# A change to a kernel

A Trainium2 kernel in raw Bass. Each change is traced through the code before it is run; then its result is given, and at the end why.

## The inputs

From the reference program:

~~~python
D_MODEL = 1024
BATCH = 1
SEQ = 512
DEPTH = 1
N_META = 16
CHUNK = 64
N_PAD = CHUNK - N_META
GLA_HEADS = 4
GLA_DK = 128
GLA_DV = 256
GLA_KEY = GLA_HEADS * GLA_DK
GLA_VAL = GLA_HEADS * GLA_DV
GATE_RANK = 16
GATE_TAU = 16.0
SSM_WIDTH = D_MODEL
SSM_GROUP = 16
SSM_GROUPS = SSM_WIDTH // SSM_GROUP
SSM_STATE = 64
D_FF = 4 * D_MODEL
EPS = 1e-6
Q_END = GLA_KEY
K_END = Q_END + GLA_KEY
V_END = K_END + GLA_VAL
R_END = V_END + GLA_VAL
A_END = R_END + GATE_RANK
U_END = A_END + SSM_WIDTH
G1_END = U_END + D_MODEL
IN_WIDTH = G1_END + D_MODEL
N_HEADS = 8
QK_NOPE_DIM = 64
QK_ROPE_DIM = 32
V_HEAD_DIM = 64
Q_LORA_RANK = 384
KV_LORA_RANK = 256
ROPE_BASE = 10000.0
Q_BLOCK = 128
QK_DIM = QK_NOPE_DIM + QK_ROPE_DIM
ATTN_WIDTH = N_HEADS * V_HEAD_DIM
CONV_CHANNELS = 512
CONV_KERNEL = 31
N_GROUPS = 4
EXPERTS_PER_GROUP = 8
TOP_K_IN_GROUP = 2
D_EXPERT = 128
IN_COLS = Q_LORA_RANK + KV_LORA_RANK + QK_ROPE_DIM + 2 * CONV_CHANNELS + 2 * D_MODEL
def setup_inputs(seed=0):
    out = dict(first_inputs(seed))
    for name, value in second_inputs(seed + 1).items():
        if name != "x":
            out[name + "_2"] = value
    return out
def setup_inputs(seed=0):
    import zlib
    import numpy as np
    out = dict(_drawn_inputs(seed))
    spreads = {}
    factors = {'a_re': 8.0,
     'b_re': 3.301,
     'b_im': 3.365,
     'c_re': 3.314,
     'c_im': 3.359,
     'b_glu': 4.515,
     'ada_b_2': 5.447,
     'norm1_g_2': 8.0,
     'norm2_g_2': 8.0,
     'q_norm_g_2': 8.0,
     'w_uq_2': 4.716,
     'kv_norm_g_2': 8.0,
     'conv_b_2': 8.0,
     'conv_ln_g_2': 8.0,
     'conv_ln_b_2': 8.0,
     'router_group_b_2': 8.0,
     'router_expert_b_2': 8.0,
     'final_norm_g_2': 2.754}
    for name, (base, spread) in spreads.items():
        noise = np.random.default_rng([zlib.crc32(name.encode()), seed]).standard_normal(out[name].shape)
        drawn = base * np.exp(spread * noise) if base else spread * noise
        out[name] = __import__('jax').numpy.asarray(drawn.astype(out[name].dtype))
    for name, factor in factors.items():
        out[name] = (out[name] * factor).astype(out[name].dtype)
    return out
~~~

## The kernel

This version passes the check below. Parts that the changes do not touch are left out, as marked.

~~~python
from contextlib import ExitStack
import math
import numpy as np
import concourse.bass as bass
from concourse import mybir
F32 = mybir.dt.float32
I32 = mybir.dt.int32
U32 = mybir.dt.uint32
F32R = mybir.dt.float32r
BF16 = mybir.dt.bfloat16
ALU = mybir.AluOpType
ACT = mybir.ActivationFunctionType
# ... lines 13 to 36 left out
PLAN = ([("k", i) for i in range(2)] + [("v", i) for i in range(4)] + [("q", i) for i in range(2)]
        + [("u", i) for i in range(4)] + [("r", i) for i in range(4)] + [("zg", i) for i in range(4)]
        + [("zs", 0), ("zs", 1)] + [("og", i) for i in range(4)])
for _j in range(4):
    PLAN += [("glua", _j), ("glub", _j)] + ([("zs", _j + 1)] if _j in (1, 2) else [])
PLAN += [("wo", i) for i in range(4)]
_a = 0
for _h in range(2):
    for _i in range(16):
        PLAN.append(("f1", 8 * _h + _i) if _i < 8 else ("f2", 8 * _h + _i - 8))
        if _i % 4 != 3:
            PLAN.append(("ada", _a))
            _a += 1
PLAN += [("cin", i) for i in range(4)] + [("lat", i) for i in range(3)]
PLAN += [("ga", i) for i in range(4)] + [("gc", i) for i in range(4)]
PLAN += [("uq", 0), ("uq", 1), ("kv", 0), ("oa", 0), ("oa", 1), ("oc", 0), ("oc", 1)] + [("wo2", i) for i in range(4)]
NU = len(PLAN)
# ... lines 54 to 66 left out
SPL = [n for n in range(NU) if PLAN[n][0] not in WHOLE]
ORDER = {n: k for k, n in enumerate(SPL)}
UNIT = {p: n for n, p in enumerate(PLAN)}
POOL_LOW = {UNIT[p] for p in [("zg", i) for i in range(4)] + [("zs", 0), ("zs", 1)] + [("cin", 3)]
# ... lines 71 to 88 left out
    def wait_ge(self, sem, value):
        if value > self.met.get(sem.name, 0):
            self.g.wait_ge(sem, value)
            self.met[sem.name] = value
# ... lines 93 to 100 left out
        before = self.tenant.get(i)
# ... lines 102 to 110 left out
    def at(self, *tile):
        return self.banks[self.place[tile]][:, :]
def program(nc, W, wmoe, mcst, vecs, cst, xT, wal, wgu, bc, rw, posr, posc, xslot, yslot, prep, bbar, ushuf, yshuf, out):
    ctx = ExitStack()
    with ctx:
# ... lines 116 to 141 left out
        def at(*name):
            if not counted:
                return values.get(name, (pe_done, 0))
            return values[name]
# ... lines 146 to 207 left out
        X, nrm, Z = tile("x", 4096, 8, 512), tile("norm_tmp", 8192, 4, 512), tile("z", 10240, 8, 512)
        rs, x2 = nrm[:, 3, :], tile("x_square", 36872, 512)
        rx, z4 = small[:, 16:20], small[:, 20:24]
# ... lines 211 to 240 left out
        OHL, OHT = nrm[:, 3, :].rearrange("p (m s) -> p m s", m=4), con("reset")[:, 0:512]
# ... lines 242 to 259 left out
        TK, TC = (slice(0, 256), slice(256, 512)), (slice(0, 2), slice(2, 4))
# ... lines 261 to 295 left out
        def tensor(g):
# ... lines 297 to 343 left out
            halves = [(n, xnh[:, :, lo:hi], xnl[:, :, lo:hi]) for n, (lo, hi) in enumerate(HALVES)]
# ... lines 345 to 347 left out
            for k in range(8):
                p.wait_ge(*at("sq", k))
                mm(ba, ones, sq[:, k % 4, 0:512], k == 0, k == 7)
                mm(bb[:, 0:16], ones, sq[:, k % 4, 512:NT], k == 0, k == 7).then_inc(*p.sig(("ms", 0), ("ms", 1), ("summed", k)))
# ... lines 352 to 355 left out
            for h, (lo, hi) in enumerate(HALVES):
                b = fresh("alow", h)[0:16, 0:hi - lo]
                p.wait_ge(*at("wal"))
                for k in range(8):
                    t = three(b, walh[:, k, :], wall[:, k, :], xnh[:, k, lo:hi], xnl[:, k, lo:hi], k == 0, k == 7)
                t.then_inc(*p.sig(("alow", h)))
                banks.close("alow", h)
            for half in range(2):
                for kg in range(2):
                    n = UNIT["v", 2 * half + kg]
                    wh, wl = weights(n, 4, 2048)
                    p.wait_ge(*at("low", n))
                    for m in range(5):
                        lo, hi = (16 + 128 * m, 144 + 128 * m) if m < 4 else (0, 16)
                        b = fresh("v", half, m) if kg == 0 else banks.at("v", half, m)
                        b = b if m < 4 else b[0:16, :]
                        for k in range(4):
                            t = three(b, xnh[:, 4 * kg + k, lo:hi], xnl[:, 4 * kg + k, lo:hi], wh[:, k, :], wl[:, k, :],
                                      kg == 0 and k == 0, kg == 1 and k == 3)
                        t.then_inc(*p.sig(("v", half, m), ("used", n)))
                        if kg:
                            banks.close("v", half, m)
                if half == 0:
                    p.wait_ge(*at("a_low"))
                    p.wait_ge(wgu_landed, 16)
                    for h in range(4):
                        for z, (lo, hi) in enumerate(HALVES):
                            b = fresh("gate", h, z)[:, 0:hi - lo]
                            mm(b, wgut[0:16, 128 * h:128 * h + 128], alow[0:16, lo:hi], True, True).then_inc(*p.sig(("gate", h, z)))
# ... lines 385 to 528 left out
            def sum_by_token(name, x, k=7, first=0):
                b = fresh(name) if k == first else banks.at(name)
                p.wait_ge(*at(name, "square", k))
                for m in range(4):
                    t = mm(b[:, m:m + 1], x[:, 128 * m:128 * m + 128], ones[:, 0:1], k == first and m == 0, k == 7)
                t.then_inc(*p.sig((name,), (name, "summed", k)))
# ... lines 535 to 543 left out
            def sum_half(name, z, x, first=True, last=True):
                b = fresh(name, z) if first else banks.at(name, z)
                for m in range(2):
                    t = mm(b[:, m:m + 1], x[:, 128 * m:128 * m + 128], ones[:, 0:1], first and m == 0, last)
                t.then_inc(*p.sig((name, z)))
                if last:
                    banks.close(name, z)
            def spread_half(name, z):
                b = fresh(name, "scale", z)
                p.wait_ge(*at("inverse", name, z))
                for m in range(2):
                    t = mm(b[:, 128 * m:128 * m + 128], rt4[:, 2 * z + m:2 * z + m + 1].to_broadcast([128, 128]), ident, True, True)
                t.then_inc(*p.sig((name, "scale", z)))
                banks.close(name, "scale", z)
            def in_halves(name, xh, xl, rows, beside):
                for z in range(2):
                    for i in range(2):
# ... lines 561 to 564 left out
                        for k in range(8):
                            p.wait_ge(*at(rows, k, z))
                            for j in range(2):
                                m = slice(128 * j, 128 * j + 128)
                                t = three(grown[j], wh[:, k, m], wl[:, k, m], xh[:, k, TK[z]], xl[:, k, TK[z]], k == 0, k == 7)
# ... lines 570 to 577 left out
            sum_by_token("mix_post", nrm[:, 2, :], first=7)
# ... lines 579 to 588 left out
            for hf in range(2):
                for i in range(16 - 2 * hf):
                    if i < 8:
                        n = 8 * hf + i
                        linear("f1", n, [(0, hh, hl)], each="h_split", after=column)
                        if (hf, i) == (1, 0):
                            b = fresh("ffn_pre")
                            p.wait_ge(*at("ffn_pre", "x_summed", 7))
                            for m in range(4):
                                t = mm(b[:, m:m + 1], x2[:, 128 * m:128 * m + 128], ones[:, 0:1], m == 0, m == 3)
                            t.then_inc(*p.sig(("ffn_pre",)))
                            banks.close("ffn_pre")
                        if (hf, i) == (1, 7):
                            p.end("end", "f1", "pe")
                    else:
                        c, kg = (i - 8) // 2, (i - 8) % 2
                        n = UNIT["f2", 8 * hf + i - 8]
                        wh, wl = weights(n, 8, 2048)
                        p.wait_ge(*at("low", n))
                        p.wait_ge(*at("f_split", 16 * hf + 8 * kg + 7))
                        for j in range(2):
                            b = fresh("f2", hf, 2 * c + j) if kg == 0 else banks.at("f2", hf, 2 * c + j)
                            for k in range(8):
                                t = three(b, wh[:, k, 128 * j:128 * j + 128], wl[:, k, 128 * j:128 * j + 128],
                                          fh[:, 8 * kg + k, :], fl[:, 8 * kg + k, :], kg == 0 and k == 0, kg == 1 and k == 7)
                                if k == 7:
                                    t.then_inc(*p.sig(("f2", hf, 2 * c + j), ("used", n), ("f_read", hf)))
                                if column:
                                    column(8 * j + k)
                            if kg:
                                banks.close("f2", hf, 2 * c + j)
                    n = UNIT["f1", 8 * hf + i] if i < 8 else UNIT["f2", 8 * hf + i - 8]
                    column = None
                    if PLAN[n + 1][0] == "ada" and PLAN[n + 1][1] % 8 == 7:
                        p.wait_ge(*at("ada_sum", PLAN[n + 1][1]))
                        column = modulation(PLAN[n + 1][1] // 8)
            def row_sum(k, z):
                p.wait_ge(*at("attn_pre", "square", k, z))
                sum_half("attn_pre", z, mt[:, k, TK[z]], k == 0, k == 7)
            for z in range(2):
                for kg in range(2):
                    n = UNIT["f2", 14 + kg]
                    wh, wl = weights(n, 8, 2048)
                    p.wait_ge(*at("low", n))
                    if (z, kg) == (1, 0):
                        p.wait_ge(*at("ada_sum", 23))
                        column = modulation(2)
                    for j in range(2):
                        b = fresh("f2", 1, 6 + j, z) if kg == 0 else banks.at("f2", 1, 6 + j, z)
                        for k in range(8):
                            t = three(b[:, 0:256], wh[:, k, 128 * j:128 * j + 128], wl[:, k, 128 * j:128 * j + 128],
                                      fh[:, 8 * kg + k, TK[z]], fl[:, 8 * kg + k, TK[z]], kg == 0 and k == 0, kg == 1 and k == 7)
                            if k == 7:
# ... lines 642 to 665 stand in the diff
                if (z, i, k) == (0, 1, 7):
                    row_sum(7, 1)
                    spread_half("attn_pre", 1)
            hb = [(0, hh2, hl2)]
            in_halves("cin", hh2, hl2, "h2_split", second_half)
            for i in range(2, 4):
                linear("cin", i, hb)
            for i in range(3):
                linear("lat", i, hb)
                if i == 0:
                    lent["conv"] = banks.take("conv")[1]
            linear("ga", 0, hb)
            sqs = [acc[:, 0, :], acc[:, 1, :], nrm[:, 0, :], nrm[:, 1, :], nrm[:, 2, :]]
            for name, lo, n in (("q_ms", 0, 3), ("kv_ms", 3, 2)):
                b = fresh(name)
                p.wait_ge(*at("lat_square", 4))
                for k in range(lo, lo + n):
                    t = mm(b, ones, sqs[k], k == lo, k == lo + n - 1)
                t.then_inc(*p.sig((name,)))
                banks.close(name)
            for i in range(1, 4):
                linear("ga", i, hb)
            for i in range(4):
                linear("gc", i, hb)
            p.end("end", "gates", "pe")
            for i in range(2):
                p.wait_ge(*at("lat_split", 2))
                linear("uq", i, [(0, qlh, qll)], 3, 1536)
            nkv = UNIT["kv", 0]
            wh, wl = weights(nkv, 2, 2048)
            p.wait_ge(*at("low", nkv))
            p.wait_ge(*at("lat_split", 4))
            for j in range(4):
                b = fresh("kh", j)
                for k in range(2):
                    t = three(b, wh[:, k, 128 * j:128 * j + 128], wl[:, k, 128 * j:128 * j + 128], kvh[:, k, :], kvl[:, k, :], k == 0, k == 1)
                t.then_inc(*p.sig(("kh", j)))
                banks.close("kh", j)
            p.end("end", "heads", "pe")
            def scores(h):
                p.wait_ge(*at("kh_ready"))
                p.wait_ge(*at("nope_ready"))
                p.wait_ge(*at("rope_ready"))
                p.wait_ge(*at("kpe_ready"))
                for m in range(4):
                    b = fresh("s", h, m)
                    mm(b, QH[0:96, h, 128 * m:128 * m + 128], KH[0:96, h, :], True, True).then_inc(*p.sig(("s", h, m), ("scored", h)))
# ... lines 713 to 748 left out
            for pr in range(4):
# ... lines 750 to 754 left out
                if pr == 1:
                    b = fresh("conv_var")
                    p.wait_ge(*at("conv_square"))
                    for c in range(4):
                        t = mm(b, ones, nrm[:, c, :], c == 0, c == 3)
# ... lines 760 to 784 left out
            sum_by_token("moe_pre", nrm[:, 2, :], first=7)
# ... lines 786 to 904 left out
        def scalar(g):
# ... lines 906 to 911 left out
            def next_high(name, i):
                k = ORDER[UNIT[name, i]] + 1
                if k < len(SPL):
                    high(SPL[k])
# ... lines 916 to 932 left out
            for k in range(8):
                a.wait_ge(x_landed[k // 2], 16)
                if k > 3:
                    a.wait_ge(*at("summed", k - 4))
# ... lines 937 to 970 left out
            for h in range(4):
                for z, (lo, hi) in enumerate(HALVES):
                    a.wait_ge(*at("gate", h, z))
                    g.activation(e1[:, h, lo:hi], banks.at("gate", h, z)[:, 0:hi - lo], ACT.Abs, bias=bg[:, h:h + 1]).then_inc(*a.sig(("gate_abs", h, z)))
# ... lines 975 to 1123 left out
            def mixed_high(lo):
                for k in range(lo, lo + 4):
# ... lines 1126 to 1172 left out
            def square(name, k, x):
                if k > 2:
                    a.wait_ge(*at(name, "summed", k - 3))
                g.activation(nrm[:, k % 3, :], x, ACT.Square).then_inc(*a.sig((name, "square", k)))
            def square_half(name, j, z, x):
                a.wait_ge(*(at(name, "added", j - 2, z) if (name, j) in (("mix_post", 6), ("mix_post", 7)) else at(name, "added", j - 2)))
                g.activation(nrm[:, j % 2, TK[z]], x, ACT.Square).then_inc(*a.sig((name, "to_add", j, z)))
            def square_to_add(name, j, x):
                if j > 2:
                    a.wait_ge(*at(name, "added", j - 2))
                g.activation(nrm[:, 2, :] if j == 0 else nrm[:, j % 2, :], x, ACT.Square).then_inc(*a.sig((name, "to_add", j)))
# ... lines 1184 to 1191 left out
            a.wait_ge(*at("end", "glu", "pe"))
            a.wait_ge(*at("end", "glu", "dve"))
            g.activation(cact, vec("c_2"), ACT.Sigmoid).then_inc(*a.sig(("c_sig",)))
            for i in range(4):
                next_high("wo", i)
                if i == 3:
                    root_table()
                for j in (2 * i, 2 * i + 1):
                    b = banks.at("wo", j, 0)
                    a.wait_ge(*at("wo", j, 0))
                    square_to_add("mix_post", j, b)
                    g.activation(Z[:, j, :], b, ACT.Copy).then_inc(*a.sig(("free", "wo", j, 0), ("wo_out", j)))
            root_by_token("mix_post")
            next_high("f1", 0)
            a.wait_ge(*at("end", "wo", "pe"))
            for k in range(8):
                a.wait_ge(*at("ffn_pre", "x", k))
                g.activation(hh[:, k, :], X[:, k, :], ACT.Identity, scale=vec("g_ffn_pre")[:, k:k + 1]).then_inc(*a.sig(("h_high", k)))
            for hf in range(2):
                for i in range(8):
                    if hf or i:
                        next_high("f1", 8 * hf + i)
                    for j in (2 * (8 * hf + i), 2 * (8 * hf + i) + 1):
                        z = j % 2
                        a.wait_ge(*at("relu", j))
                        if hf:
                            a.wait_ge(*at("f_read", 0))
                        g.activation(fh[:, j % 16, :], nrm[:, 2 * z, :], ACT.Square).then_inc(*a.sig(("f_high", j)))
                for i in range(8 - hf):
                    next_high("f2", 8 * hf + i)
                    if i % 2 == 0:
                        continue
                    for j in (i - 1, i):
                        if hf == 0:
                            if j == 0:
                                a.wait_ge(*at("ffn_pre", "x_summed", 7))
                            a.wait_ge(*at("f2", 0, j))
                            g.activation(Z[:, j, :], banks.at("f2", 0, j), ACT.Copy).then_inc(*a.sig(("free", "f2", 0, j), ("f2_half", j)))
                        else:
                            a.wait_ge(*at("f2_out", j))
                            square_to_add("ffn_post", j, Z[:, j, :])
                    if hf and i == 5:
                        root_table()
            def last_square(j, z):
                a.wait_ge(*at("f2_out", j, z))
                square_half("ffn_post", j, z, Z[:, j, TK[z]])
# ... lines 1238 to 1245 stand in the diff
            def h_high(k, z):
                a.wait_ge(*at("h2_value", k, z))
                g.activation(hh2[:, k, TK[z]], mt[:, k, TK[z]], ACT.Identity, bias=ada[0][:, k:k + 1]).then_inc(*a.sig(("h2_high", k, z)))
            def conv_rows(i, z):
                for j in (2 * i, 2 * i + 1):
                    a.wait_ge(*at("cin", j, z))
                    g.activation(CA[:, j, TK[z]], banks.at("cin", j, z)[:, 0:256], ACT.Copy).then_inc(*a.sig(("free", "cin", j, z), ("cin_out", j)))
# ... lines 1253 to 1269 stand in the diff
            for k in range(8):
                h_high(k, 1)
            conv_rows(1, 0)
            next_high("cin", 1)
            conv_rows(0, 1)
            conv_rows(1, 1)
            next_high("cin", 2)
            def conv_gate(i):
                for j in (2 * i, 2 * i + 1):
                    a.wait_ge(*at("cin", j, 0))
                    a.wait_ge(*at("conv_zero"))
                    g.activation(CU[:, j - 4, 30:542], banks.at("cin", j, 0), ACT.Sigmoid).then_inc(*a.sig(("free", "cin", j, 0), ("cin_out", j)))
            a.wait_ge(*at("angles"))
            g.activation(TR[:, 1, :], TR[:, 2, :], ACT.Sin).then_inc(*a.sig(("sin",)))
            g.activation(TR[:, 0, :], TR[:, 2, :], ACT.Abs).then_inc(*a.sig(("cos_abs",)))
            a.wait_ge(*at("cos_angle"))
            g.activation(TR[:, 0, :], TR[:, 0, :], ACT.Sin).then_inc(*a.sig(("cos",)))
            conv_gate(2)
            next_high("cin", 3)
            conv_gate(3)
            for i in range(3):
                next_high("lat", i)
                for j in (2 * i, 2 * i + 1):
                    if j < 5:
                        a.wait_ge(*at("lat", j, 0))
                        g.activation(LAT[:, j, :], banks.at("lat", j, 0), ACT.Copy).then_inc(*a.sig(("free", "lat", j, 0), ("lat_out", j)))
            sqs = [acc[:, 0, :], acc[:, 1, :], nrm[:, 0, :], nrm[:, 1, :], nrm[:, 2, :]]
            for k in range(5):
                a.wait_ge(*at("lat_out", k))
                g.activation(sqs[k], LAT[:, k, :], ACT.Square).then_inc(*a.sig(("lat_square", k)))
            next_high("ga", 0)
            sigmoids("ga", 0, lambda j: GA[:, j, :])
            next_high("ga", 1)
            root(("q_ms",), rs, 384, 512)
            next_high("ga", 2)
            sigmoids("ga", 1, lambda j: GA[:, j, :])
            for name, lo, n, h in (("q_ms", 0, 3, qlh), ("kv_ms", 3, 2, kvh)):
                if lo:
                    next_high("ga", 3)
                    a.wait_ge(*at("lat_value", 2))
                    root((name,), rs, 256, 512)
                    sigmoids("ga", 2, lambda j: GA[:, j, :])
                for k in range(n):
                    a.wait_ge(*at("lat_value", lo + k))
                    g.activation(h[:, k, :], LAT[:, lo + k, :], ACT.Copy).then_inc(*a.sig(("lat_high", lo + k)))
            sigmoids("ga", 3, lambda j: GA[:, j, :])
# ... lines 1316 to 1351 left out
            for h in range(8):
# ... lines 1353 to 1358 left out
                if h == 1:
                    for c in range(4):
                        a.wait_ge(*at("conv_centred", c))
                        g.activation(nrm[:, c, :], CO[:, c, :], ACT.Square).then_inc(*a.sig(("conv_square",)))
# ... lines 1363 to 1369 left out
            for c in range(4):
# ... lines 1371 to 1373 left out
                g.activation(nrm[:, c % 3, :], CO[:, c, :], ACT.Sigmoid).then_inc(*a.sig(("conv_sig", c)))
# ... lines 1375 to 1487 left out
        def low(t, g, n):
            t.wait_ge(*at("high", n))
            hi = wst[:, side(n), 0, :].bitcast(F32)
            g.tensor_tensor(wst[:, side(n), 1, :], ringt[:, n % RING, :], hi, SUB).then_inc(*t.sig(("low", n), ("released", n)))
        def vector(g):
            v = Tally(g, dve_done, values)
            def next_low(name, i):
                k = ORDER[UNIT[name, i]] + 1
                if k < len(SPL) and SPL[k] not in POOL_LOW:
                    low(v, g, SPL[k])
# ... lines 1498 to 1518 left out
            def alow_out():
                for h, (lo, hi) in enumerate(HALVES):
                    v.wait_ge(*at("alow", h))
                    g.tensor_copy(alow[0:16, lo:hi], banks.at("alow", h)[0:16, 0:hi - lo]).then_inc(*v.sig(("free", "alow", h), ("a_low",)))
# ... lines 1523 to 1596 left out
            next_low("k", 0)
# ... lines 1598 to 1616 left out
            next_low("k", 1)
# ... lines 1618 to 1622 left out
            next_low("v", 0)
            for cb in range(4):
                turns(cb)
            next_low("v", 1)
# ... lines 1627 to 1629 left out
            for h in range(4):
                for z, (lo, hi) in enumerate(HALVES):
                    v.wait_ge(*at("gate_abs", h, z))
                    g.tensor_scalar(LA[:, h, lo:hi], banks.at("gate", h, z)[:, 0:hi - lo], bg[:, h:h + 1], 0.0, ADD, ALU.min).then_inc(
                        *v.sig(("free", "gate", h, z)))
            next_low("v", 2)
# ... lines 1636 to 1640 left out
            next_low("v", 3)
# ... lines 1642 to 1679 left out
            next_low("q", 0)
            weights_out(3)
            next_low("q", 1)
# ... lines 1683 to 1720 left out
            next_low("u", 0)
            weights_out(5)
            for h in range(4):
# ... lines 1724 to 1732 left out
                if h < 3:
                    next_low("u", h + 1)
                else:
                    next_low("r", 0)
# ... lines 1737 to 1845 left out
            for cb in range(8):
# ... lines 1847 to 1852 left out
                if cb in (0, 2):
                    next_low("r", 1 + cb // 2)
# ... lines 1855 to 1871 left out
            next_low("zs", 1)
            for i in range(4):
                next_low("og", i)
# ... lines 1875 to 1879 left out
            for i in range(4):
                next_low("glua", i)
# ... lines 1882 to 1886 left out
                next_low("glub", i)
# ... lines 1888 to 1896 left out
                if i in (1, 2):
                    next_low("zs", i + 1)
            v.end("end", "glu", "dve")
            def sums(name, j):
                if j:
                    v.wait_ge(*at(name, "to_add", j))
                    g.tensor_tensor(nrm[:, 2, :], nrm[:, 2, :], nrm[:, j % 2, :], ADD).then_inc(*v.sig((name, "added", j), (name, "square", j)))
                    v.wait_ge(*v.own())
            def sums_half(name, j, z):
                if j:
                    v.wait_ge(*at(name, "to_add", j, z))
                    g.tensor_tensor(nrm[:, 2, TK[z]], nrm[:, 2, TK[z]], nrm[:, j % 2, TK[z]], ADD).then_inc(
                        *v.sig((name, "added", j, z), (name, "square", 7, z)))
                    v.wait_ge(*v.own())
            def inverse_half(name, z, times=None):
                v.wait_ge(*at("root", name, z))
                g.reciprocal(rt4[:, TC[z]], rt4[:, TC[z]]).then_inc(*v.sig(*([] if times is not None else [("inverse", name, z)])))
                if times is not None:
                    v.wait_ge(*v.own())
                    g.tensor_tensor(rt4[:, TC[z]], rt4[:, TC[z]], times[:, TC[z]], MUL).then_inc(*v.sig(("inverse", name, z)))
            def residual_half(name, after, z, gain, then=None, beside=None):
                scale = banks.at(after, "scale", z)[:, 0:256]
                v.wait_ge(*at(after, "scale", z))
                for k in range(10):
                    if k < 8:
# ... lines 1922 to 1926 left out
                        g.scalar_tensor_tensor(out=Z[:, k, TK[z]], in0=Z[:, k, TK[z]], scalar=gain[:, k:k + 1], in1=scale, op0=MUL, op1=MUL).then_inc(
                            *v.sig((name, "z", k, z), ("free", after, "scale", z)))
                        if k % 2 == 0:
                            v.wait_ge(*v.own())
                            g.tensor_tensor(X[:, k, TK[z]], X[:, k, TK[z]], Z[:, k, TK[z]], ADD).then_inc(*v.sig((name, "x", k, z)))
# ... lines 1932 to 1950 left out
                        v.wait_ge(res_landed[1], 16)
                    if k < 8:
                        if name == "ffn_pre":
                            v.wait_ge(*at("wo_out", k))
                        g.scalar_tensor_tensor(out=Z[:, k, :], in0=Z[:, k, :], scalar=gain[:, k:k + 1], in1=scale, op0=MUL, op1=MUL).then_inc(
                            *v.sig((name, "z", k), ("free", after, "scale")))
                        if k % 2 == 0:
                            v.wait_ge(*v.own())
                            g.tensor_tensor(X[:, k, :], X[:, k, :], Z[:, k, :], ADD).then_inc(*v.sig((name, "x", k)))
                    if then and k > 1:
                        then(k - 2)
            def split_h(k):
                if k == 0:
                    v.wait_ge(*at("end", "wo", "pe"))
                v.wait_ge(*at("h_high", k))
                g.scalar_tensor_tensor(out=hl[:, k, :], in0=X[:, k, :], scalar=vec("g_ffn_pre")[:, k:k + 1], in1=hh[:, k, :].bitcast(F32),
                                       op0=MUL, op1=SUB).then_inc(*v.sig(("h_split", k)))
            for i in range(4):
                next_low("wo", i)
                for j in (2 * i, 2 * i + 1):
                    sums("mix_post", j)
            residual("ffn_pre", "mix_post", vec("g_mix_post"), split_h)
            v.wait_ge(*at("c_sig"))
            g.tensor_tensor(cact, cact, vec("c_2"), MUL).then_inc(*v.sig())
            v.wait_ge(*v.own())
            def ada_begin(n):
                q, k = PLAN[n][1] // 8, PLAN[n][1] % 8
                u = ringt[:, n % RING, :]
                v.wait_ge(*landed(n))
                if k == 0:
                    if q:
                        v.wait_ge(*at("ada", q - 1))
                    g.tensor_scalar(adab, u, cact[:, 0:1], None, MUL).then_inc(*v.sig(("released", n)))
                else:
                    v.wait_ge(*at("ada_sum", PLAN[n][1] - 1))
                    g.scalar_tensor_tensor(out=adab, in0=u, scalar=cact[:, k:k + 1], in1=adab, op0=MUL, op1=ADD).then_inc(*v.sig(("released", n)))
                v.end("ada_sum", PLAN[n][1])
            def ada_end(n):
                q = PLAN[n][1] // 8
                v.wait_ge(*at("ada", q))
                g.tensor_tensor(adat[:, 16 * q:16 * q + 16], banks.at("ada", q)[:, 0:16], vec("ada_b_2")[:, 16 * q:16 * q + 16], ADD).then_inc(
                    *v.sig(("free", "ada", q), ("modulation", q)))
            summed = None
            for hf in range(2):
                for i in range(16):
                    n = UNIT["f1", 8 * hf + i] if i < 8 else UNIT["f2", 8 * hf + i - 8]
# ... lines 1997 to 2002 stand in the diff
                        break
                    if hf or i:
                        next_low(*PLAN[n])
                    if i < 8:
                        for j in (2 * (8 * hf + i), 2 * (8 * hf + i) + 1):
                            r, s = nrm[:, 2 * (j % 2), :], nrm[:, 2 * (j % 2) + 1, :]
                            v.wait_ge(*at("f1", j, 0))
                            g.tensor_scalar(r, banks.at("f1", j, 0), 0.0, None, MAX).then_inc(
                                *v.sig(("free", "f1", j, 0), ("relu", j)))
                            v.wait_ge(*v.own())
                            g.tensor_tensor(s, r, r, MUL).then_inc(*v.sig())
                            v.wait_ge(*v.own())
                            v.wait_ge(*at("f_high", j))
                            g.tensor_tensor(fl[:, j % 16, :], s, fh[:, j % 16, :].bitcast(F32), SUB).then_inc(*v.sig(("f_split", j)))
                        if (hf, i) == (1, 1):
                            v.wait_ge(*at("ffn_pre"))
                            g.tensor_scalar(rx, banks.at("ffn_pre")[:, 0:4], 1.0 / 1024, eps, MUL, ADD).then_inc(*v.sig(("free", "ffn_pre")))
                            v.wait_ge(*v.own())
                            g.reciprocal(rx, rx).then_inc(*v.sig())
                    elif i % 2 and hf and i < 15:
                        for j in (i - 9, i - 8):
                            v.wait_ge(*at("f2", 1, j))
                            v.wait_ge(*at("f2_half", j))
                            g.tensor_tensor(Z[:, j, :], Z[:, j, :], banks.at("f2", 1, j), ADD).then_inc(*v.sig(("free", "f2", 1, j), ("f2_out", j)))
                            sums("ffn_post", j)
                    if summed:
                        ada_end(summed)
                        if beside:
                            ada_begin(n + 1)
                    summed = n + 1 if beside and PLAN[n + 1][1] % 8 == 7 else None
            def last_row(j, z):
                v.wait_ge(*at("f2", 1, j, z))
                v.wait_ge(*at("f2_half", j))
                g.tensor_tensor(Z[:, j, TK[z]], Z[:, j, TK[z]], banks.at("f2", 1, j, z)[:, 0:256], ADD).then_inc(
                    *v.sig(("free", "f2", 1, j, z), ("f2_out", j, z)))
            def z_squares(z):
                v.wait_ge(*at("ffn_post", z))
                g.tensor_tensor(z4[:, TC[z]], banks.at("ffn_post", z)[:, 0:2], rx[:, TC[z]], MUL).then_inc(*v.sig(("free", "ffn_post", z)))
                v.wait_ge(*v.own())
                g.tensor_tensor(z4[:, TC[z]], z4[:, TC[z]], rx[:, TC[z]], MUL).then_inc(*v.sig(("z_square", z)))
            def h_value(k, z):
                v.wait_ge(*at("attn_pre", "x", k, z))
                g.scalar_tensor_tensor(out=mt[:, k, TK[z]], in0=X[:, k, TK[z]], scalar=g1[:, k:k + 1], in1=banks.at("attn_pre", "scale", z)[:, 0:256],
                                       op0=MUL, op1=MUL).then_inc(*v.sig(("h2_value", k, z), ("free", "attn_pre", "scale", z)))
            def h_split(k, z):
                v.wait_ge(*at("h2_high", k, z))
                g.scalar_tensor_tensor(out=hl2[:, k, TK[z]], in0=mt[:, k, TK[z]], scalar=ada[0][:, k:k + 1], in1=hh2[:, k, TK[z]].bitcast(F32),
# ... lines 2050 to 2062 stand in the diff
            sums_half("ffn_post", 7, 0)
            z_squares(0)
# ... lines 2065 to 2072 stand in the diff
                v.wait_ge(*v.own())
# ... lines 2074 to 2088 stand in the diff
            h_rows(1)
            next_low("cin", 1)
            v.wait_ge(pos_landed, 32)
            g.tensor_copy(pos_f, pint.bitcast(I32)).then_inc(*v.sig())
            def convolve(c):
                cw = vec("conv_w_2").rearrange("p (c k) -> p c k", k=31)
                v.wait_ge(*at("conv_input", c))
                grown = banks.at("conv")
                if c == 0:
                    v.wait_ge(*at("free", *lent["conv"]))
                for k in range(31):
                    i = CU[:, c, k:k + 512]
                    if k == 0:
                        v.wait_ge(*v.own())
                        g.tensor_scalar(grown, i, cw[:, c, 0:1], vec("conv_b_2")[:, c:c + 1], MUL, ADD).then_inc(*v.sig())
                    else:
                        v.wait_ge(*v.own())
                        o = CO[:, c, :] if k == 30 else grown
                        g.scalar_tensor_tensor(out=o, in0=i, scalar=cw[:, c, k:k + 1], in1=grown, op0=MUL, op1=ADD).then_inc(
                            *v.sig(("convolved",), ("free", "conv")))
            def conv_product(j):
                v.wait_ge(*at("cin_out", j))
                o = CU[:, j - 4, 30:542]
                g.tensor_tensor(o, o, CA[:, j - 4, :], MUL).then_inc(*v.sig(("conv_input", j - 4)))
            def rope(o, b, free):
                v.wait_ge(*v.own())
                g.tensor_tensor(KP[64:96, 0, :], b[64:96, :], TR[64:96, 0, :], MUL).then_inc(*v.sig())
                g.tensor_tensor(KP[64:96, 1, :], b[96:128, :], TR[96:128, 1, :], MUL).then_inc(*v.sig(free))
                v.wait_ge(*v.own())
                g.tensor_tensor(o, KP[64:96, 0, :], KP[64:96, 1, :], ADD).then_inc(*v.sig(("rope_ready",)))
            v.wait_ge(*v.own())
            PR = TR[:, 2, :]
            g.tensor_scalar(PR, pos_f[:, 0:512], con("freq"), None, MUL).then_inc(*v.sig())
            v.wait_ge(*v.own())
            reduce_angle(PR, PR, TR[:, 0, :])
            g.tensor_scalar(PR, PR, PI_IN, -PI_IN, ALU.min, MAX).then_inc(*v.sig(("angles",)))
            v.wait_ge(*at("cos_abs"))
            g.tensor_scalar(TR[:, 0, :], TR[:, 0, :], -1.0, math.pi / 2, MUL, ADD).then_inc(*v.sig(("cos_angle",)))
            v.wait_ge(*at("sin"))
            g.tensor_scalar(TR[:, 1, :], TR[:, 1, :], con("sign"), None, MUL).then_inc(*v.sig(("signed",)))
            for m in range(4):
                g.tensor_scalar(MK[:, m, :], pos_f[:, 0:512], pos_f[:, 512 + m:513 + m], BIG, ALU.is_gt, MUL).then_inc(*v.sig(("pos_read",)))
            conv_product(4)
            conv_product(5)
            convolve(0)
            conv_product(6)
            conv_product(7)
# ... lines 2136 to 2140 left out
            for name, lo, n, dim, h, l, gain in (("q_ms", 0, 3, 384, qlh, qll, "q_norm_g_2"), ("kv_ms", 3, 2, 256, kvh, kvl, "kv_norm_g_2")):
                inverse(rs, "root", name)
                v.wait_ge(*v.own())
                for k in range(n + 1):
                    if k < n:
                        v.wait_ge(*at("lat_out", lo + k))
                        g.scalar_tensor_tensor(out=LAT[:, lo + k, :], in0=LAT[:, lo + k, :], scalar=vec(gain)[:, k:k + 1], in1=rs,
                                               op0=MUL, op1=MUL).then_inc(*v.sig(("lat_value", lo + k)))
                    if k:
                        v.wait_ge(*at("lat_high", lo + k - 1))
                        g.tensor_tensor(l[:, k - 1, :], LAT[:, lo + k - 1, :], h[:, k - 1, :].bitcast(F32), SUB).then_inc(*v.sig(("lat_split", lo + k - 1)))
# ... lines 2152 to 2155 left out
            for i in range(2):
                next_low("uq", i)
# ... lines 2158 to 2165 left out
            next_low("kv", 0)
# ... lines 2167 to 2195 left out
            for pr in range(4):
# ... lines 2197 to 2207 left out
                if pr == 1:
                    next_low("oa", 0)
# ... lines 2210 to 2226 left out
            next_low("oa", 1)
            oa_out(1)
            for i in range(2):
                next_low("oc", i)
# ... lines 2231 to 2238 left out
            for i in range(4):
                if i < 3:
                    next_low("wo2", i)
# ... lines 2242 to 2442 left out
        def gpsimd(g):
            q = Tally(g, pool_done, values)
            def next_low(name, i):
                k = ORDER[UNIT[name, i]] + 1
                if k < len(SPL) and SPL[k] in POOL_LOW:
                    q.wait_ge(*q.own())
                    low(q, g, SPL[k])
# ... lines 2450 to 2495 left out
            next_low("r", 3)
            gate_r(3)
            for i in range(4):
                next_low("zg", i)
            next_low("zs", 0)
# ... lines 2501 to 2505 left out
            def residual_half(name, z):
                for k in (1, 3, 5, 7):
                    q.wait_ge(*at(name, "z", k, z))
                    q.wait_ge(*q.own())
                    g.tensor_tensor(X[:, k, TK[z]], X[:, k, TK[z]], Z[:, k, TK[z]], ADD).then_inc(*q.sig((name, "x", k, z)))
# ... lines 2511 to 2519 left out
            residual_half("attn_pre", 0)
            residual_half("attn_pre", 1)
# ... lines 2522 to 2524 left out
            for name, n in (("cin", 4), ("lat", 3), ("ga", 4), ("gc", 4)):
                for i in range(n):
                    next_low(name, i)
            q.wait_ge(*at("end", "gates", "pe"))
            next_low("uq", 0)
# ... lines 2530 to 2532 left out
            next_low("uq", 1)
            for c in range(4):
                q.wait_ge(*at("conv_sig", c))
                q.wait_ge(*q.own())
                g.tensor_tensor(CO[:, c, :], CO[:, c, :], nrm[:, c % 3, :], MUL).then_inc(*q.sig(("conv_silu", c)))
# ... lines 2538 to 2565 left out
        def sync(g):
# ... lines 2567 to 2571 left out
            def loads(lo, hi):
                for n in range(lo, min(hi, NU)):
# ... lines 2574 to 2628 left out
            loads(UNIT["wo", 0] + RING + 1, UNIT["cin", 0] + RING + 1)
# ... lines 2630 to 2633 left out
            loads(UNIT["cin", 0] + RING + 1, NU)
# ... lines 2635 to 2695 left out
def layout(a):
# ... lines 2697 to 2701 left out
    parts = {
        "u": lay(w[:, 3088:4112][:, turned], 256), "k": lay(w[:, 512:1024], 256), "q": lay(w[:, 0:512], 256),
        "v": np.stack([w[512 * kg:512 * kg + 512, 1024 + 512 * hf:1536 + 512 * hf].reshape(4, 128, 512)
                       .transpose(1, 0, 2).reshape(128, 2048) for hf in range(2) for kg in range(2)]),
# ... lines 2706 to 2717 left out
    parts["cin"] = lay(w[:, 672:1696], 256)
# ... lines 2719 to 2730 left out
    W = np.stack([parts[n][i] for n, i in PLAN])
# ... lines 2732 to 2768 left out
~~~

## The check

Each version is built for the chip and then run in the instruction-level simulator with its race detector on. The run must end, and the outputs must be finite and agree with the reference within bounds. A version can fail by a data race, a semaphore race, a deadlock, NaN or inf, wrong values, a read of memory that it has not written, or a refusal by the build. The simulator fills memory that was never written with NaN and refuses most reads of bytes that still belong to an earlier tile.

## Change 1, to the kernel above

~~~diff
--- before.py
+++ after.py
@@ -642,24 +642,26 @@
                                 t.then_inc(*p.sig(("f2", 1, 6 + j, z), ("used", n), ("f_read", 1)))
                             if (z, kg) == (1, 0):
                                 column(8 * j + k)
-                            if (z, kg, j) == (1, 1, 1) and k in (3, 5, 7):
-                                row_sum(k // 2 - 1, 0)
+                            if (z, kg, j, k) == (1, 0, 0, 3):
+                                p.wait_ge(*at("ffn_post", "square", 7, 0))
+                                sum_half("ffn_post", 0, nrm[:, 2, TK[0]])
+                            if (z, kg, j) == (1, 1, 0) and k > 1:
+                                row_sum(k - 2, 0)
+                            if (z, kg, j, k) == (1, 1, 1, 1):
+                                row_sum(6, 0)
+                                row_sum(7, 0)
+                            if (z, kg, j, k) == (1, 1, 1, 5):
+                                spread_half("attn_pre", 0)
                         if kg:
                             banks.close("f2", 1, 6 + j, z)
                         if (z, kg, j) == (1, 0, 0):
-                            p.wait_ge(*at("ffn_post", "square", 7, 0))
-                            sum_half("ffn_post", 0, nrm[:, 2, TK[0]])
-                        if (z, kg, j) == (1, 0, 1):
                             spread_half("ffn_post", 0)
             p.end("end", "ffn", "pe")
-            for k in range(3, 8):
-                row_sum(k, 0)
-            spread_half("attn_pre", 0)
             def second_half(z, i, k):
-                if (z, i, k) == (0, 0, 3):
+                if (z, i, k) == (0, 0, 4):
                     p.wait_ge(*at("ffn_post", "square", 7, 1))
                     sum_half("ffn_post", 1, nrm[:, 2, TK[1]])
-                if (z, i, k) == (0, 0, 6):
+                if (z, i, k) == (0, 0, 7):
                     spread_half("ffn_post", 1)
                 if (z, i) == (0, 1) and k:
                     row_sum(k - 1, 1)
@@ -1238,8 +1240,8 @@
             def z_root(z):
                 a.wait_ge(*at("z_square", z))
                 g.activation(rt4[:, TC[z]], z4[:, TC[z]], ACT.Sqrt, scale=1.0 / 1024, bias=eps).then_inc(*a.sig(("root", "ffn_post", z)))
-            def x_squares(z):
-                for k in range(8):
+            def x_squares(z, lo=0, hi=8):
+                for k in range(lo, hi):
                     a.wait_ge(*at("attn_pre", "x", k, z))
                     a.wait_ge(*at("end", "f1", "pe"))
                     g.activation(mt[:, k, TK[z]], X[:, k, TK[z]], ACT.Square).then_inc(*a.sig(("attn_pre", "square", k, z)))
@@ -1253,17 +1255,19 @@
             last_square(6, 0)
             last_square(7, 0)
             z_root(0)
+            x_squares(0, 0, 6)
             next_high("f2", 15)
-            x_squares(0)
-            last_square(6, 1)
+            x_squares(0, 6, 8)
             root_half("attn_pre", 0)
-            next_high("cin", 0)
             for k in range(8):
                 h_high(k, 0)
                 if k == 0:
+                    last_square(6, 1)
+                if k == 1:
+                    next_high("cin", 0)
+                if k == 3:
                     last_square(7, 1)
-                if k == 4:
-                    z_root(1)
+            z_root(1)
             x_squares(1)
             conv_rows(0, 0)
             root_half("attn_pre", 1)
@@ -1997,6 +2001,11 @@
                     beside = PLAN[n + 1][0] == "ada"
                     if (hf, i) == (0, 0):
                         next_low(*PLAN[n])
+                    if (hf, i) == (1, 14):
+                        next_low(*PLAN[n])
+                        ada_begin(n + 1)
+                        summed = None
+                        continue
                     if beside and not summed:
                         ada_begin(n + 1)
                     if (hf, i) == (1, 15):
@@ -2050,13 +2059,12 @@
                                        op0=ADD, op1=SUB).then_inc(*v.sig(("h2_split", k, z), ("h2_split", k)))
             def h_rows(z, beside=None):
                 v.wait_ge(*at("attn_pre", "scale", z))
-                for k in range(9):
-                    if k < 8:
-                        h_value(k, z)
-                    if k:
-                        h_split(k - 1, z)
+                for k in range(8):
+                    h_value(k, z)
                     if beside:
                         beside(k)
+                    for j in ((), (0,), (1,), (), (2,), (3,), (4,), (5, 6, 7))[k]:
+                        h_split(j, z)
             last_row(6, 0)
             sums_half("ffn_post", 6, 0)
             last_row(7, 0)
@@ -2065,8 +2073,6 @@
             inverse_half("ffn_post", 0, rx)
             residual_half("attn_pre", "ffn_post", 0, vec("g_ffn_post"))
             ada_end(UNIT["ada", 23])
-            last_row(6, 1)
-            sums_half("ffn_post", 6, 1)
             v.wait_ge(*v.own())
             for gs, name, sc in ((g1, "norm1_g_2", ada[1]), (g2, "norm2_g_2", ada[4])):
                 g.tensor_scalar(gs, sc, 1.0, None, ADD).then_inc(*v.sig())
@@ -2074,15 +2080,18 @@
                 g.tensor_tensor(gs, gs, vec(name), MUL).then_inc(*v.sig())
             next_low("f2", 15)
             inverse_half("attn_pre", 0)
-            last_row(7, 1)
             def between(k):
+                if k == 0:
+                    last_row(6, 1)
                 if k == 1:
+                    sums_half("ffn_post", 6, 1)
+                if k == 3:
+                    last_row(7, 1)
+                if k == 4:
                     sums_half("ffn_post", 7, 1)
-                if k == 4:
-                    z_squares(1)
-                if k == 6:
-                    inverse_half("ffn_post", 1, rx)
             h_rows(0, between)
+            z_squares(1)
+            inverse_half("ffn_post", 1, rx)
             next_low("cin", 0)
             residual_half("attn_pre", "ffn_post", 1, vec("g_ffn_post"))
             inverse_half("attn_pre", 1)
~~~

### Trace

1. The hunks, in order.
- PE, last two `f2` units: the `ffn_post` 0 sum moves to (z,kg,j,k)=(1,0,0,3) and its spread to after (1,0,0). The `attn_pre` row sums move into (1,1,0) k=2..7 and (1,1,1,1), and the `attn_pre` 0 spread to (1,1,1,5). `second_half` moves from k=3 and 6 to k=4 and 7. This touches PSUM banks, `nrm[:, 2]`, `mt` and `rt4`.
- ACT `x_squares`: gains a range.
- ACT order: squares 0..5, `next_high("f2", 15)`, squares 6 and 7, root, then `h_high` rows with `last_square(6, 1)`, `next_high("cin", 0)` and `last_square(7, 1)` between them. `z_root(1)` comes last.
- DVE at (hf,i)=(1,14): low part first, then `ada_begin`, then `continue`.
- DVE `h_rows`: a new split table.
- DVE tail: `last_row(6, 1)`, its sum and `last_row(7, 1)` go into `between`. `z_squares(1)` and `inverse_half` 1 come after `h_rows`.

2. The (1,14) iteration. By `PLAN`, each half adds 12 ada units, and `f2` 14 is followed by `ada` 23, then `f2` 15. At i=13 the next unit is `ada` 22, and 22 % 8 = 6 leaves `summed = None`. The old trip at i=14 therefore did `ada_begin(23)`, the low part of `f2` 15, and no body, since 14 is even. The new trip does the same two in the other order. At i=15 the loop breaks before `summed` is used, and `ada_end(UNIT["ada", 23])` stands later. Is the high part of `f2` 15 issued? ACT's loop `range(8 - hf)` reaches i=6, so `next_high("f2", 14)` makes it. Could its load need `ada` 23 released? `f2` 15 follows `ada` 23 directly, and slots are `n % RING`, so only a one-slot ring would require that. Closed.

3. Does the early `ffn_post` 0 sum deadlock? PE at (1,0,0,3) waits for `("ffn_post", "square", 7, 0)`. DVE gets there through `last_row(6, 0)`, `last_row(7, 0)` and `sums_half`, which need banks finished in z=0 and ACT's `last_square(6, 0)` and `(7, 0)`. None needs z=1. PE's entry to (1,0) needs `ada_sum` 23, which DVE ends before its last rows. The spread after j=0 needs `inverse` 0, which needs `z_root(0)`; that needs `z_squares(0)`, which needs the sum just issued. Closed.

4. ACT and PE around `cin` 0. Squares 0..5 wait for `("attn_pre", "x", k, 0)`, made by DVE on even k and by Pool's `for k in (1, 3, 5, 7)` on odd k, after the `ffn_post` scale. PE takes row k-2 at (1,1,0), k=2..7, so rows 0..5, all before ACT's possibly blocking `next_high("f2", 15)`. That call makes the high part of `cin` 0. Its slot wait is in left-out lines; if it waits for `f2` 14 to be used, the last use is (1,0,1,7), before any row sum. Rows 6 and 7 are then squared, and PE takes them at (1,1,1,1). All eight rows enter once, with `k == 0` opening and `k == 7` closing.

5. The `attn_pre` 0 spread at (1,1,1,5). It waits for DVE's inverse. DVE first does `ada_end` (PE's column finished in (1,0,1)), the gain rows, and the low part of `cin` 0, whose high part ACT issued already. `inverse_half` waits for ACT's `root_half`, fed by PE at (1,1,1,1). `last_row(7, 1)`, which needs PE's k=7, no longer stands ahead of the inverse. No cycle.

6. `h_rows(0, between)` by hand. k=0: value 0, `last_row(6, 1)`. k=1: value 1, sum 6, split 0. k=2: value 2, split 1. k=3: value 3, `last_row(7, 1)`. k=4: value 4, sum 7, split 2. k=5 gives split 3, k=6 split 4, k=7 splits 5, 6 and 7. All eight splits occur once. ACT runs high 0, square 6, high 1, high part of `cin` 1, highs 2 and 3, square 7, highs 4..7. Sum 6 needs square 6, which follows high 0, which needs only value 0. Split 1 needs high 1. Sum 7 needs square 7, behind high 3, which needs value 3; that value is already issued. The high part of `cin` 1 can need PE's last use of `f2` 15, and PE is past its last wait there. Closed.

7. The second half. PE at `cin` (0,0,4) follows split 4 and waits for sum 7, made at DVE k=4. DVE's `z_squares(1)` follows all splits and reads that sum. `z_root(1)` follows `h_high(7, 0)`, whose value exists. PE at (0,0,7) waits for the inverse, which DVE gives before its next blocking work. `cin` 1's low part needs the high part ACT issued after row 1. Closed.

8. Do `nrm` halves collide? PE reads `nrm[:, 2, TK[0]]`, while the moved sums write `nrm[:, 2, TK[1]]`. Squares 6 and 7 of half 1 use `nrm[:, 0]` and `nrm[:, 1]` under `at(name, "added", j - 2)`. For sum 7 after sum 6, `v.wait_ge(*v.own())` orders the chain. `rt4` columns for the two halves are `TC[0]` and `TC[1]`. Closed.

9. Same-engine reads on DVE. The skill page on VectorE says its DRAIN does not make read after write safe. `g1` is read by `h_value` without an own wait right before it. However, `at("attn_pre", "scale", 0)` follows PE's wait for `inverse_half`, a later DVE instruction than the `g1` writes. `Z` rows 6 and 7 of half 1 are likewise covered through the later scale wait. The `mt` overwrite by `h_value` follows that scale too, and hence the row sums on PE. Closed.

10. PSUM banks. The allocator is left out. If the bank longest closed is taken, and there are 8, the order is ada A, `f2` 6,1 B, sum C, scale D, `f2` 7,1 E, `attn_pre` sum F, and the `attn_pre` scale takes the bank of `f2` 1,6,0, freed by `last_row(6, 0)` long before. The danger would be that scale taking B: `last_row(6, 1)` frees B only after DVE has that scale, which would hang. Under the assumed rotation B is several takes away. The `cin` 0 banks are then those of `f2` 1,7,0 and C, both free. Each sum has its own bank, so its opening flag clears no other group's bits.

11. The early scale also releases writes to `hh2` and `hl2` before PE's k=6 and 7. Could those tiles share bytes with `fh` or `fl`? Their addresses are left out. ACT's `h_high` 0 and 1 and DVE's splits 0 and 1 can precede the last matmul. DVE's splits 2 onward follow `last_row(7, 1)`, which waits for it. The exposed writes are half 0 of rows 0 and 1, while the outstanding matmuls read `fh[:, 14..15, TK[1]]` and the same of `fl`. A row-aligned alias at the start of `fh` or `fl` would not meet those reads; an odd placement would. Rows 2 onward of `hh2` rest on the high part of `cin` 1 waiting for `f2` 15, in unseen lines.

12. Weighing. No printed line gives a cycle, a missing row or an unordered access. The riskiest new access is the early write of `hh2`/`hl2` beside the last two `f2` contraction steps; what mostly closes it is `last_row(7, 1)` at k=3 and the row distance in step 11. Second is the bank rotation. The forecast is a pass, with a data race as the leading alternative.

Verdict before the run: it passes the check (chance of passing: 83 in 100).

### Result

The version passed the check. It also gave the right result on a Trainium2 chip.

## Why change 1 passed

A near version deadlocked:

~~~text
DeadlockException: Deadlock detected!
simulate(): machine quiescent with 43 timeline(s) still parked — deadlock:
  core 0 I-11700: parked on SemWait { wait: SyncWait { sync_type: semaphore, id: 101, ant_name: Some("act_done"), wait_mode: sem_ge_imm, wait_value: Some(506), wait_reg: None }, receive_overhead_ns: 7 }
  core 0 I-13191: parked on SemWait { wait: SyncWait { sync_type: semaphore, id: 102, ant_name: Some("dve_done"), wait_mode: sem_ge_imm, wait_value: Some(872), wait_reg: None }, receive_overhead_ns: 8 }
[cut]
~~~

From that version to this one:

~~~diff
--- before.py
+++ after.py
@@ -1268,6 +1268,5 @@
                 if k == 3:
                     last_square(7, 1)
-                if k == 6:
-                    z_root(1)
+            z_root(1)
             x_squares(1)
             conv_rows(0, 0)
~~~

The riskiest point is where ACT's `z_root(1)` stands relative to its `h_high` rows. It waits for `("z_square", 1)`, which DVE signals in `z_squares(1)`, issued after `h_rows(0, between)`. The last pass of `h_rows`, `(5, 6, 7)`, waits for `("h2_high", 7, 0)`, made by `h_high(7, 0)`. The passing version calls `z_root(1)` only after the `for k in range(8)` loop, so all eight rows are issued before ACT waits for `("z_square", 1)`.

The near version calls it at `if k == 6:`. There ACT has issued rows 0 to 6 and parks before row 7. DVE reaches split 7 and needs row 7, while the `z_squares(1)` that would free ACT stands behind that split. Its run ends with 43 parked timelines. The two printed waits, `act_done` at 506 and `dve_done` at 872, are likely DVE's wait for row 7 and Pool's wait in `residual_half("attn_pre", 1)`; the message does not name the pair.

The deciding rule comes from the code: each engine takes its waits in program order, so a wait may not stand ahead of the instruction its producer needs. The message confirms the deadlock. The chip result was reported right for the passing version; the near version on a chip is not run.

The trace in hindsight. One sentence of step 5 is false: it says that `last_row(7, 1)` no longer stands ahead of the inverse, but the diff removes that call from just after `inverse_half("attn_pre", 0)`. What stood ahead of the inverse and moved was `last_row(6, 1)` with its sum. The step's conclusion of no cycle does not depend on this. Steps 6 and 7 decided it: step 6 counts splits 5, 6 and 7 at k=7, and step 7 puts `z_squares(1)` after all splits and `z_root(1)` after `h_high(7, 0)`, which is the edge the near version breaks. Neither step says that a call at k=6 would close a cycle.

Step 10 rests on an assumed bank rotation, and step 11 on unprinted addresses and slot waits; steps 2 and 4 also rest in part on left-out slot waits. The pass shows that neither the bank order nor the early `hh2` and `hl2` writes failed in this run, but does not show the reason. The right chip result is one more observation, not a proof of ordering.

To carry over. When a change moves a producer such as `z_squares(1)` behind a whole loop on one engine, check that the other engine's wait for it stands after every instruction that loop waits for, down to the last row.
